# A change to a kernel

A Trainium2 kernel in raw Bass. Each change is traced through the code before it is run; then its result is given, and at the end why.

## The inputs

From the reference program:

~~~python
D_MODEL = 1024
BATCH = 1
SEQ = 256
DEPTH = 2
DEC_BATCH = 8
DEC_SEQ = 1
PAST_LEN = 2048
PAGE_SIZE = 128
GDN_HEAD_DIM = 128
GDN_HEADS = D_MODEL // GDN_HEAD_DIM
GDN_DK = GDN_HEAD_DIM
GDN_DV = GDN_HEAD_DIM
GDN_CONV = 4
GDN_CHUNK = 64
GDN_QK_W = GDN_HEADS * GDN_DK
GDN_V_W = GDN_HEADS * GDN_DV
GDN_CONV_CH = 2 * GDN_QK_W + GDN_V_W
GDN_IN_COLS = GDN_CONV_CH + GDN_V_W + 2 * GDN_HEADS
SC_WIDTH = 3
D_FF = ((8 * D_MODEL // 3) + 255) // 256 * 256
N_EXPERTS = 8
TOP_K = 2
D_FF_EXPERT = 7 * D_MODEL // 2
N_EVEN_LAYERS = (DEPTH + 1) // 2
N_ODD_LAYERS = DEPTH // 2
ALPHA = (2.0 * DEPTH) ** 0.25
BETA_INIT = (8.0 * DEPTH) ** -0.25
LN_EPS = 1e-5
NORM_EPS = 1e-6
kernel_name = 'hybrid_gdn_shortconv_moe_step'
_drawn_inputs = setup_inputs
def setup_inputs(seed: int = 0) -> dict:
    key = jax.random.key(seed)
    ks = jax.random.split(key, 24)
    nrm = lambda k, shape, s: jax.random.normal(k, shape, jnp.float32) * s
    dt = jnp.exp(jax.random.uniform(ks[9], (N_EVEN_LAYERS, GDN_HEADS), jnp.float32,
                                    minval=math.log(1e-3), maxval=math.log(1e-1)))
    return {
        'x_prompt': nrm(ks[0], (BATCH, SEQ, D_MODEL), 1.0),
        'x_sample': nrm(ks[1], (DEC_BATCH, DEC_SEQ, D_MODEL), 1.0),
        'state_gdn_S': nrm(ks[2], (N_EVEN_LAYERS, DEC_BATCH, GDN_HEADS, GDN_DK, GDN_DV), 0.1),
        'state_gdn_conv': nrm(ks[3], (N_EVEN_LAYERS, DEC_BATCH, GDN_CONV - 1, GDN_CONV_CH), 1.0),
        'state_sconv': nrm(ks[4], (N_ODD_LAYERS, DEC_BATCH, SC_WIDTH - 1, D_MODEL), 1.0),
        'ln_g': 1.0 + nrm(ks[5], (DEPTH, 2, D_MODEL), 0.02),
        'ln_b': nrm(ks[6], (DEPTH, 2, D_MODEL), 0.02),
        'gdn_w_in': nrm(ks[7], (N_EVEN_LAYERS, D_MODEL, GDN_IN_COLS), D_MODEL ** -0.5),
        'gdn_conv_w': nrm(ks[8], (N_EVEN_LAYERS, GDN_CONV, GDN_CONV_CH), GDN_CONV ** -0.5),
        'gdn_a_log': jnp.log(jax.random.uniform(ks[10], (N_EVEN_LAYERS, GDN_HEADS), jnp.float32,
                                                minval=1.0, maxval=16.0)),
        'gdn_dt_bias': dt + jnp.log(-jnp.expm1(-dt)),
        'gdn_norm_w': 1.0 + nrm(ks[11], (N_EVEN_LAYERS, GDN_DV), 0.02),
        'gdn_w_out': nrm(ks[12], (N_EVEN_LAYERS, GDN_V_W, D_MODEL), GDN_V_W ** -0.5 * BETA_INIT),
        'sc_w_in': nrm(ks[13], (N_ODD_LAYERS, D_MODEL, 3 * D_MODEL), D_MODEL ** -0.5),
        'sc_conv_w': nrm(ks[14], (N_ODD_LAYERS, SC_WIDTH, D_MODEL), SC_WIDTH ** -0.5),
        'sc_w_out': nrm(ks[15], (N_ODD_LAYERS, D_MODEL, D_MODEL), D_MODEL ** -0.5 * BETA_INIT),
        'ffn_w_gu': nrm(ks[16], (N_EVEN_LAYERS, D_MODEL, 2 * D_FF), D_MODEL ** -0.5),
        'ffn_w_down': nrm(ks[17], (N_EVEN_LAYERS, D_FF, D_MODEL), D_FF ** -0.5 * BETA_INIT),
        'moe_w_router': nrm(ks[18], (N_ODD_LAYERS, D_MODEL, N_EXPERTS), D_MODEL ** -0.5),
        'moe_w_gu': nrm(ks[19], (N_ODD_LAYERS, N_EXPERTS, D_MODEL, 2 * D_FF_EXPERT), D_MODEL ** -0.5),
        'moe_w_down': nrm(ks[20], (N_ODD_LAYERS, N_EXPERTS, D_FF_EXPERT, D_MODEL),
                          D_FF_EXPERT ** -0.5 * BETA_INIT),
    }
def setup_inputs(seed=0):
    import zlib
    import numpy as np
    out = dict(_drawn_inputs(seed))
    spreads = {}
    factors = {'gdn_norm_w': 7.139}
    for name, (base, spread) in spreads.items():
        noise = np.random.default_rng([zlib.crc32(name.encode()), seed]).standard_normal(out[name].shape)
        drawn = base * np.exp(spread * noise) if base else spread * noise
        out[name] = __import__('jax').numpy.asarray(drawn.astype(out[name].dtype))
    for name, factor in factors.items():
        out[name] = (out[name] * factor).astype(out[name].dtype)
    return out
~~~

## The kernel

This version passes the check below. Parts that the changes do not touch are left out, as marked.

~~~python
import concourse.bass as bass
from concourse import mybir
from contextlib import ExitStack
import math
D = 1024
KT = D // 128
NP, NS = 256, 8
N = NP + NS
HEADS = 8
CH = 128
NCH = NP // CH
LEVELS = 7
# ... lines 13 to 18 left out
EX = 8
FE = 3584
ALPHA = 4.0 ** 0.25
LN_EPS, NORM_EPS = 1e-5, 1e-6
SLOT = 2048
RAW, SPLIT = 7, 3
UNITS = FE // 512
EXPERT_SLOTS = 6 * UNITS
CAP = 128
TILES = -(-N // CAP)
# ... lines 29 to 34 left out
MOE0 = SCO0 + D // 256
WORDS = 53184
class Steps:
    def __init__(self, engine, semaphore, base=0):
        self.engine, self.semaphore, self.base, self.count = engine, semaphore, base, 0
# ... lines 40 to 43 left out
    def wait(self):
        self.engine.wait_ge(self.semaphore, self.base + self.count)
def hybrid_step(nc, x_prompt, x_sample, state_gdn_S, state_gdn_conv, state_sconv, ln_g, ln_b, gdn_w_in,
# ... lines 47 to 53 left out
    with ExitStack() as ctx:
        base = -(-nc.sbuf_base // 32) * 32
        ctx.enter_context(nc.sbuf_tensor("arena", [128, WORDS], F32))
        cursor = [base]
        def place(name, shape, dtype=F32, at=None):
            size = 4 * math.prod(shape[1:])
            size += -size % 32
            offset = cursor[0] if at is None else at
            if at is None:
                cursor[0] += size
            assert offset + size <= base + WORDS * 4, (name, offset + size - base)
            return nc.alloc_sbuf_tensor_at(name, shape, dtype, offset=offset)
        def sem(name):
            return ctx.enter_context(nc.semaphore(name))
        raw = place("raw", [128, RAW, SLOT])
        high = place("high", [128, SPLIT, SLOT], F32R)
        low = place("low", [128, RAW, SLOT], F32R, at=base)
        ident = place("ident", [128, 128])
# ... lines 72 to 89 left out
        region = cursor[0]
# ... lines 91 to 99 left out
        DM = place("DM", [128, NCH, HEADS, CH])
        a_at = cursor[0]
        AT = place("AT", [128, NCH, HEADS, CH])
        S = place("S", [128, HEADS, 128])
# ... lines 104 to 134 left out
        ln_at = base + WORDS * 4 - 4 * (KT * N + 3 * N) - 64
# ... lines 136 to 156 left out
        acc = place("acc", [128, 3, D], at=region + 12 * D)
        hx = place("hx", [128, 2, 512], at=region + 24 * D)
        sgx = place("sgx", [128, 2, 512], at=region + 28 * D)
        hth = place("hth", [128, 2, 512], F32R, at=region + 32 * D)
        htl = place("htl", [128, 2, 512], F32R, at=region + 36 * D)
        ysb = place("ysb", [128, D], at=region + 40 * D)
        xrow = place("xrow", [128, D], at=region + 44 * D)
        rows_a = place("rows_a", [128, 3, D], at=region + 48 * D)
        tab_at = region + 60 * D
        JOBS = EX * TILES
# ... lines 167 to 173 left out
        before = place("before", [128, EX, EX], at=tab_at + 2016)
        top = place("top", [128, 3], at=tab_at + 2272)
        total = place("total", [128, EX], at=tab_at + 2304)
        most = place("most", [128, 4], at=tab_at + 2336)
        rounds_i = place("rounds_i", [1, 2], I32, at=tab_at + 2368)
        flag = place("flag", [128, 8], at=tab_at + 2400)
# ... lines 180 to 184 left out
        row_f = place("row_f", [128, 2, 3], at=tab_at + 2880)
        row_i = place("row_i", [128, 2, 3], I32, at=tab_at + 2912)
        gate_ab = place("gate_ab", [128, 2, 3], at=tab_at + 2944)
        stats = place("stats", [128, 3, 2, 6], at=tab_at + 2976)
        moments = place("moments", [128, 3, 2], at=tab_at + 3136)
        rstd_n = place("rstd_n", [128, 3], at=tab_at + 3168)
        gbw = place("gbw", [128, KT, 2, EX], at=tab_at + 3200)
        sgb = place("sgb", [128, 2, EX], at=tab_at + 3712)
        nmr = place("nmr", [128, 3], at=tab_at + 3776)
        seat_i = place("seat_i", [128, CAP], I32, at=tab_at + 3808)
        seat = place("seat", [128, CAP], at=tab_at + 4320)
        onehot = place("onehot", [128, 3, CAP], at=region + 24 * D)
        xf = place("xf", [128, KT, CAP], at=region + 74 * D)
        vec2_g = place("vec2_g", [128, D], at=region + 52 * D)
        vec2_b = place("vec2_b", [128, D], at=region + 56 * D)
        vec_g = place("vec_g", [128, D], at=region + 66 * D)
# ... lines 201 to 207 stand in the diff
        bank = [ctx.enter_context(nc.psum_tensor(f"bank{i}", [128, 512], F32)) for i in range(8)]
        def heads(b):
            return bank[b][:, :].rearrange("p (h i) -> p h i", h=4)
        raw_in = [sem(f"raw_in{i}") for i in range(RAW)]
        high_ready, low_ready, slot_used = sem("high_ready"), sem("low_ready"), sem("slot_used")
        x_in, nat_in, small_in, vecs_in, wab_ready, dec_copied = (
            sem("x_in"), sem("nat_in"), sem("small_in"), sem("vecs_in"), sem("wab_ready"), sem("dec_copied"))
        s0_in = [sem(f"s0_in{i}") for i in range(3)]
        gate_out, gate_in = sem("gate_out"), sem("gate_in")
        sf_in = [sem(f"sf_in{i}") for i in range(2)]
        ss_out = [sem(f"ss_out{i}") for i in range(2)]
        hist_out = sem("hist_out")
        const_ready, mask_ready, pool_step = sem("const_ready"), sem("mask_ready"), sem("pool_step")
        dve_step, act_step = sem("dve_step"), sem("act_step")
        xT_psum, xh_ready, xl_ready = sem("xT_psum"), sem("xh_ready"), sem("xl_ready")
        nat_T, taps_ready, ab_psum = sem("nat_T"), sem("taps_ready"), sem("ab_psum")
        proj_out, conv_done, silu_done, tail_psum, tail_sb, tail_out = (
            sem("proj_out"), sem("conv_done"), sem("silu_done"), sem("tail_psum"), sem("tail_sb"), sem("tail_out"))
# ... lines 226 to 233 left out
        d_ready, e_ready, eg_ready, qs_ready, kk_psum, at_ready, qkp_psum, qkm_ready, tt0_ready = (
            sem("d_ready"), sem("e_ready"), sem("eg_ready"), sem("qs_ready"), sem("kk_psum"),
            sem("at_ready"), sem("qkp_psum"), sem("qkm_ready"), sem("tt0_ready"))
        nat_psum, nat_ready, p1_psum, p1_ready, dd_psum, t_ready = (
            sem("nat_psum"), sem("nat_ready"), sem("p1_psum"), sem("p1_ready"), sem("dd_psum"), sem("t_ready"))
        vn_psum, vn_ready, s_psum, s_ready, ks_psum, r_ready, o_psum = (
            sem("vn_psum"), sem("vn_ready"), sem("s_psum"), sem("s_ready"), sem("ks_psum"), sem("r_ready"), sem("o_psum"))
        osq_ready, osq_psum, osq_log, osq_inv, on_ready = (
            sem("osq_ready"), sem("osq_psum"), sem("osq_log"), sem("osq_inv"), sem("on_ready"))
        res_ready, mean_psum, xc_ready, lnsq_ready, var_psum, var_inv, var_root, scaled, x_new = (
            sem("res_ready"), sem("mean_psum"), sem("xc_ready"), sem("lnsq_ready"), sem("var_psum"), sem("var_inv"),
            sem("var_root"), sem("scaled"), sem("x_new"))
        gate_silu, h_ready, hh_ready, hl_ready = sem("gate_silu"), sem("h_ready"), sem("hh_ready"), sem("hl_ready")
        c_copied, u_ready, sy_ready, yh_ready, yl_ready = (
            sem("c_copied"), sem("u_ready"), sem("sy_ready"), sem("yh_ready"), sem("yl_ready"))
        stail_psum, stail_sb, stail_out = sem("stail_psum"), sem("stail_sb"), sem("stail_out")
        sgb_psum, nmr_ready, onehot_ready, xf_ready = (
            sem("sgb_psum"), sem("nmr_ready"), sem("onehot_ready"), sem("xf_ready"))
        logit_psum, top_ready, ex_ready, sel_ready, rank_psum, tiles_ready, xn_psum, xn_ready = (
            sem("logit_psum"), sem("top_ready"), sem("ex_ready"), sem("sel_ready"), sem("rank_psum"),
            sem("tiles_ready"), sem("xn_psum"), sem("xn_ready"))
# ... lines 255 to 261 stand in the diff
        b_in = [sem(f"b_in{i}") for i in range(3)]
        vec_in, var_ready, log_ready, rstd_ready, y_ready, y_out = (
            sem("vec_in"), sem("var_ready"), sem("log_ready"), sem("rstd_ready"), sem("y_ready"), sem("y_out"))
        def cols(w, at, n=256):
            return w[:, at:at + n].rearrange("(k p) f -> p k f", p=128)
# ... lines 267 to 276 left out
        def unit_first(u):
            return 0 if u == 0 else 4 + 6 * (u - 1)
        def down_first(u):
            return 8 + 6 * u if u < UNITS - 1 else EXPERT_SLOTS - 2
        def load(eng, n, src, before=0):
            r = n % RAW
            dst = raw[:, r, :].rearrange("p (k f) -> p k f", k=src.shape[1])
            if not isinstance(before, int) or n >= RAW:
                eng.wait_ge(slot_used, before + (n - RAW + 1))
            eng.dma_start(dst, src).then_inc(raw_in[r], 16)
        def split_high(eng, n, before=0, rounds=0):
# ... lines 288 to 291 left out
        def split_low(eng, n, before=0):
# ... lines 293 to 295 left out
        def dense_slot(pe, n, b, act_h, act_l, arrive=None, between=None):
            wh = high[:, n % SPLIT, :].rearrange("p (k f) -> p k f", k=KT)
            wl = low[:, n % RAW, :].rearrange("p (k f) -> p k f", k=KT)
            pe.wait_ge(high_ready, n + 1)
            for t in range(2):
                f = slice(128 * t, 128 * t + 128)
                out = bank[b + t][:, 0:N]
                for k in range(KT):
                    if arrive is not None and t == 0:
                        arrive(k)
                    pe.matmul(out, wh[:, k, f], act_h[:, k, :], start=k == 0, stop=False)
                    pe.matmul(out, wh[:, k, f], act_l[:, k, :], start=False, stop=False)
                    if between is not None and k % 3 != 2:
                        between(t, k - k // 3)
                if t == 0:
                    pe.wait_ge(low_ready, n + 1)
                for k in range(KT):
                    if between is not None and k in (3, 6):
                        between(t, 5 + k // 3)
                    last = pe.matmul(out, wl[:, k, f], act_h[:, k, :], start=False, stop=k == KT - 1)
# ... lines 316 to 321 stand in the diff
            return 4 * (s - 1) + 2 * c + g + 1
        def halves(block, s, second):
            return block.rearrange("p h (n t r) -> p h n t r", t=2, r=1 << s)[:, :, :, second, :]
        def packed(b, part, s):
            return bank[b][:, 256 * part:256 * part + 256].rearrange("p (h n r) -> p h n r", h=4, r=1 << s)
# ... lines 327 to 331 left out
        def _(sp_):
            sp_.dma_start(xnat[:, :, :], x_prompt[0].rearrange("(c p) d -> p c d", p=128)).then_inc(x_in, 16)
            sp_.dma_start(xsnat[:, :], x_sample[:, 0, :]).then_inc(x_in, 16)
            for n, src in enumerate(dense):
                load(sp_, n, src)
                if n == 0:
                    for j in range(TAPS - 1):
                        sp_.dma_start(taps_nat[8 * j:8 * j + 8, :], state_gdn_conv[0, :, j, :]).then_inc(nat_in, 16)
                    sp_.dma_start(taps_nat[24:28, :], gdn_conv_w[0]).then_inc(nat_in, 16)
                    sp_.dma_start(wab[:, :, :], gdn_w_in[0][:, 4 * D:4 * D + 16].rearrange("(k p) f -> p k f", p=128))\
                        .then_inc(nat_in, 16)
            tiles = sp_.alloc_register("sp_tiles")
            sp_.reg_mov(tiles, 1)
            with sp_.Fori(0, tiles) as t:
                with sp_.Fori(0, EX) as e:
                    job = t * EX + e
                    done = job * EXPERT_SLOTS
# ... lines 349 to 355 left out
                    def down(u):
                        for kh in range(2):
                            n = MOE0 + down_first(u) + kh
                            at = 512 * u + 256 * kh
                            load(sp_, n, moe_w_down[0, bass.ds(e, 1), at:at + 256, :]
                                 .rearrange("a (k p) f -> p (a k) f", p=128), before=done)
                    for u in range(UNITS):
                        gate_up(u)
                        if u == 1:
                            sp_.wait_ge(y_sb, job * 2 + 2)
                            sp_.dma_start(tok[bass.ds(job, 1), :, :].rearrange("a p d -> p (a d)"), ysb[:, :])\
                                .then_inc(y_stored, 16)
                        if u == 3:
                            sp_.wait_ge(xg_psum, job * 2 + 2)
                            sp_.wait_ge(scattered, 96)
                            sp_.dma_start(xrow[:, :], tok[bass.ds(job + 2, 1), :, :].rearrange("a p d -> p (a d)"))\
                                .then_inc(xrow_in, 16)
                        if u:
                            down(u - 1)
# ... lines 375 to 386 stand in the diff
                    sp_.dma_start(y_sample[:, 0, :], acc[0:NS, 2, :]).then_inc(y_out, 16)
                else:
                    sp_.dma_start(y_prompt[0, 128 * tt:128 * tt + 128, :], acc[:, tt, :]).then_inc(y_out, 16)
        @block.gpsimd
        def _(pool):
            step = Steps(pool, pool_step)
            pool.memset(ident[:, :], 0.0).then_inc(pool_step, 1)
# ... lines 394 to 486 left out
            for a in range(2):
                ins = pool.tensor_tensor(gbw[:, :, a, :], wr[:, :, :], vecs[:, :, 4 * a + 2:4 * a + 3].to_broadcast([128, KT, EX]),
# ... lines 489 to 503 left out
            step(pool.affine_select(out=valid[:, 2, :], in_=valid[:, 2, :], compare_op=ALU.is_ge, fill=0.0,
                                    base=NS - 1, pattern=[[0, EX]], channel_multiplier=-1))
            step(pool.affine_select(out=before[:, :, :], in_=before[:, :, :], compare_op=ALU.is_ge, fill=0.0,
                                    base=-1, pattern=[[1, EX], [-1, EX]], channel_multiplier=0))
# ... lines 508 to 517 left out
            pool.wait_ge(zero_out, 16 * (JOBS + 2))
            for c in range(2):
                for tt in range(3):
                    n_tok = 128 if tt < 2 else NS
                    pool.indirect_dma_start(
                        out=tok_rows, out_offset=bass.IndirectOffsetOnAxis(ap=row_i[0:n_tok, c, tt:tt + 1], axis=0),
                        in_=xn[0:n_tok, tt, :], in_offset=None).then_inc(scattered, 16)
            pool.wait_ge(scattered, 96)
            pool.wait_ge(tiles_ready, 1)
            final = pool.value_load(rounds_i[0:1, 1:2], min_val=EX - 1, max_val=JOBS - 1)
            def gather_rows(c, tt, to, semaphore):
                n_tok = 128 if tt < 2 else NS
                pool.indirect_dma_start(
                    out=to[0:n_tok, tt, :], out_offset=None, in_=tok_rows,
                    in_offset=bass.IndirectOffsetOnAxis(ap=row_i[0:n_tok, c, tt:tt + 1], axis=0)).then_inc(semaphore, 16)
            pool.wait_ge(y_stored, final * 16 + 16)
            step(pool.tensor_tensor(flag[:, 3:4], flag[:, 0:1], flag[:, 1:2], ALU.add))
# ... lines 535 to 544 stand in the diff
            pool.wait_ge(hist_out, 48)
            pool.wait_ge(tail_out, 32)
            for i in range(2):
                pool.wait_ge(ss_out[i], 64)
            pool.wait_ge(stail_out, 32)
        @block.scalar
        def _(act):
            step = Steps(act, act_step)
            for k in range(KT):
                act.wait_ge(xT_psum, k + 1)
                act.activation(xh[:, k, :], bank[k][:, 0:N], ACT.Copy).then_inc(xh_ready, 1)
# ... lines 556 to 560 left out
            act.activation(wabh[:, :, 32:40], wab[:, :, 8:16], ACT.Copy).then_inc(wab_ready, 1)
# ... lines 562 to 568 left out
            for n in range(OUT0):
                act.wait_ge(slot_used, n + 1)
                for t in range(2):
                    f = 2 * n + t
                    src = bank[2 * (n % 2) + t][:, 0:N]
# ... lines 574 to 652 left out
            for i in range(4):
                c, g = i // 2, i % 2
                act.wait_ge(nat_psum, 4 + i + 1)
                for h in range(4):
                    ins = act.activation(Vn[:, c, 4 * g + h, :], heads(4 * c + 2 + g)[:, h, :], ACT.Copy,
# ... lines 658 to 660 left out
            for i in range(4):
                c, g = i // 2, i % 2
                act.wait_ge(nat_psum, 8 + i + 1)
                for h in range(4):
                    ins = act.activation(Kn[:, c, 4 * g + h, :], heads(4 * c + 2 + g)[:, h, :], ACT.Copy,
# ... lines 666 to 726 left out
            for i in range(FF // 256):
# ... lines 728 to 743 left out
                if 1 <= i <= HEADS:
                    h = i - 1
                    act.wait_ge(sf_in[h % 2], 32 * (h // 2 + 1))
                    for b in range(NS):
                        ins = act.activation(dB[:, h % 2, b, :], dB[:, h % 2, b, :], ACT.Copy, scale=kS[:, h, b:b + 1])
# ... lines 749 to 782 left out
            for tt in range(3):
                for h in range(2):
                    p = 128 if tt < 2 else NS
                    act.activation(xn[0:p, tt, 512 * h:512 * h + 512], bank[row_bank(tt, h)][0:p, :], ACT.Identity,
                                   scale=rstd_n[0:p, tt:tt + 1], bias=nmr[0:p, tt:tt + 1]).then_inc(xn_ready, 1)
            act.wait_ge(top_ready, 1)
            act.activation(gates[:, :, :], gates[:, :, :], ACT.Exp).then_inc(ex_ready, 1)
            def gathered(jobs):
                for g in range(2):
                    act.wait_ge(xf_ready, jobs * 2 + (g + 1))
# ... lines 793 to 822 stand in the diff
            act.wait_ge(log_ready, 2)
            act.activation(rstd_n[:, :], rstd_n[:, :], ACT.Exp, scale=-0.5).then_inc(rstd_ready, 1)
        @block.vector
        def _(dve):
            step = Steps(dve, dve_step)
            for k in range(KT):
                dve.wait_ge(xh_ready, k + 1)
                step(dve.tensor_copy(xres[:, k, :], bank[k][:, 0:N]))
                dve.tensor_tensor(xl[:, k, :], bank[k][:, 0:N], xh[:, k, :].bitcast(F32), ALU.subtract).then_inc(xl_ready, 1)
            for n in range(SPLIT):
                split_low(dve, n)
                if n == 0:
                    dve.wait_ge(wab_ready, 1)
                    for a in range(2):
                        ins = dve.tensor_tensor(wabl[:, :, 32 * a:32 * a + 8], wab[:, :, 8 * a:8 * a + 8],
                                                wabh[:, :, 32 * a:32 * a + 8].bitcast(F32), ALU.subtract)
                    ins.then_inc(wab_ready, 1)
# ... lines 840 to 857 left out
            def sample_conv(f0, f1):
                new, tmp = qkv[:, f0:f1, NP:N], sconv_tmp[:, f0:f1, :]
                dve.wait_ge(conv_done, f1)
                for j in range(TAPS):
# ... lines 862 to 865 left out
                    if j:
                        ins = dve.tensor_tensor(new, new, tmp, ALU.add)
# ... lines 868 to 872 left out
            def decay_exponent(c):
                for h in range(HEADS):
                    ins = dve.tensor_scalar(DM[:, c, h, :], gB[:, h, CH * c:CH * c + CH], gcol[:, c, 0, h:h + 1], 0.0,
# ... lines 876 to 880 left out
            def key_products(k):
                hs = slice(4 * k, 4 * k + 4)
# ... lines 883 to 886 left out
            def query_products(k):
                hs = slice(4 * k, 4 * k + 4)
# ... lines 889 to 891 left out
            def dec_out(i):
                for s in (2 * i, 2 * i + 1):
                    src = bank[dec_bank(s)][:, N:N + 32].rearrange("p (a h two) -> p h a two", a=2, h=8)
                    part = lambda w: w[:, :, :].rearrange("p h (a s) -> p h a s", a=2)[:, :, :, s]
                    step(dve.tensor_tensor(part(tmpS), src[:, :, :, 1], part(aS), ALU.mult))
                    ins = dve.tensor_tensor(part(osqs), src[:, :, :, 0], part(aS), ALU.mult)
# ... lines 898 to 1186 left out
            for tt in range(3):
                p = 128 if tt < 2 else NS
                ins = dve.bn_aggr(moments[0:p, tt, :], stats[0:p, tt, :, :].rearrange("p g s -> p (g s)"))
# ... lines 1190 to 1237 left out
            step(dve.tensor_scalar(first_at[:, :, :], sel[:, :, :], -65536.0, 65536.0, ALU.mult, ALU.add))
            step.wait()
            for tt in range(3):
                ins = dve.tensor_scalar(onehot[:, tt, :], seat[:, :], last_at[:, tt, 0:1], None, ALU.is_equal)
            ins.then_inc(onehot_ready, 1)
            step(dve.tensor_tensor(first_at[:, :, :], first_at[:, :, :], last_at[:, :, :], ALU.add))
            step(dve.tensor_reduce(row_f[:, 1, :], last_at[:, :, :], X, ALU.max))
            step.wait()
            step(dve.tensor_reduce(row_f[:, 0, :], first_at[:, :, :], X, ALU.min))
            step.wait()
            dve.tensor_scalar(row_i[:, :, :], row_f[:, :, :], -1.0, None, ALU.add).then_inc(rows_ready, 1)
# ... lines 1249 to 1255 stand in the diff
            dve.tensor_scalar(rounds_i[0:1, 1:2], most[0:1, 3:4], float(EX), -1.0, ALU.mult, ALU.add).then_inc(tiles_ready, 1)
            dve.wait_ge(ex_ready, 1)
            step(dve.tensor_tensor(gates[:, :, :], gates[:, :, :], sel[:, :, :], ALU.mult))
            step.wait()
            step(dve.tensor_reduce(top[:, :], gates[:, :, :], X, ALU.add))
            step.wait()
# ... lines 1262 to 1265 left out
            step(dve.tensor_tensor(gates[:, :, :], gates[:, :, :], top[:, :].rearrange("p (t o) -> p t o", o=1)
                                   .to_broadcast([128, 3, EX]), ALU.mult))
            for c, at in enumerate((first_at, last_at)):
                step(dve.tensor_tensor(at[:, :, :], at[:, :, :], row_f[:, c, :].rearrange("p (t o) -> p t o", o=1)
                                       .to_broadcast([128, 3, EX]), ALU.is_equal))
            step.wait()
            for at in (first_at, last_at):
                step(dve.tensor_tensor(at[:, :, :], at[:, :, :], gates[:, :, :], ALU.mult))
# ... lines 1274 to 1279 stand in the diff
                    for d in range(4 * g, 4 * g + 4):
                        ins = dve.tensor_scalar(xf[:, d, :], heads(2 + g)[:, d % 4, :], vecs[:, d, 2:3], vecs[:, d, 6:7],
                                                ALU.mult, ALU.add)
                    ins.then_inc(xf_ready, 1)
                for g in range(2):
                    dve.wait_ge(xgh_ready, jobs * 2 + (g + 1))
                    dve.tensor_tensor(xgl[:, 4 * g:4 * g + 4, :], xf[:, 4 * g:4 * g + 4, :], xgh[:, 4 * g:4 * g + 4, :].bitcast(F32),
                                      ALU.subtract).then_inc(xgl_ready, 1)
            gathered(0)
            for tt in range(3):
                step(dve.scalar_tensor_tensor(acc[:, tt, :], xn[:, tt, :], ALPHA, vec2_g[:, :], ALU.mult, ALU.mult))
# ... lines 1291 to 1334 stand in the diff
                step.wait()
                ins = dve.bn_aggr(moments[:, tt, :], stats[:, tt, :, :].rearrange("p g s -> p (g s)"))
                if tt == 1:
                    ins.then_inc(var_ready, 1)
                else:
                    step(ins)
# ... lines 1341 to 1343 left out
            for tt in (2, 0, 1):
                step(dve.scalar_tensor_tensor(acc[:, tt, :], acc[:, tt, :], moments[:, tt, 0:1], vec_g[:, :],
# ... lines 1346 to 1348 left out
            for tt in (2, 0, 1):
                dve.scalar_tensor_tensor(acc[:, tt, :], acc[:, tt, :], rstd_n[:, tt:tt + 1], vec_b[:, :],
                                         ALU.mult, ALU.add).then_inc(y_ready, 1)
        @block.tensor
        def _(pe):
            pe.wait_ge(const_ready, 5)
            pe.wait_ge(x_in, 32)
            idn = ident[:, :]
# ... lines 1357 to 1589 left out
            for n in range(DOWN0, SCI0):
                wh = high[:, n % SPLIT, :].rearrange("p (k f) -> p k f", k=2)
                wl = low[:, n % RAW, :].rearrange("p (k f) -> p k f", k=2)
                pe.wait_ge(high_ready, n + 1)
                f = 2 * (n - DOWN0)
                for d in range(KT):
                    ds = slice(128 * d, 128 * d + 128)
# ... lines 1597 to 1600 left out
                for d in range(KT):
                    ds = slice(128 * d, 128 * d + 128)
# ... lines 1603 to 1627 left out
            def row_tiles(k):
                h = k // 4
                for tt in range(3):
                    n_tok = 128 if tt < 2 else NS
# ... lines 1632 to 1650 left out
            for tt in range(3):
                n_tok = 128 if tt < 2 else NS
# ... lines 1653 to 1665 left out
            def transpose_rows(jobs):
                pe.wait_ge(xrow_in, jobs * 16)
                for g in range(2):
                    for d in range(4):
                        ds = slice(512 * g + 128 * d, 512 * g + 128 * d + 128)
                        last = pe.transpose(heads(2 + g)[:, d, :], xrow[:, ds], idn)
# ... lines 1672 to 1674 left out
            for g in range(2):
                for d in range(4 * g, 4 * g + 4):
                    for tt in range(3):
                        n_tok = 128 if tt < 2 else NS
                        last = pe.matmul(heads(2 + g)[:, d % 4, :], xn[0:n_tok, tt, 128 * d:128 * d + 128], onehot[0:n_tok, tt, :],
                                         start=tt == 0, stop=tt == 2)
# ... lines 1681 to 1749 stand in the diff
_OUTS = [(1, 256, 1024), (8, 1, 1024), (1, 1, 8, 128, 128), (1, 8, 8, 128, 128), (1, 1, 3, 3072), (1, 8, 3, 3072),
         (1, 1, 2, 1024), (1, 8, 2, 1024)]
def kernel(**inputs):
    import numpy as _np
    import concourse.bacc as _bacc
    from concourse import mybir as _mybir
# ... lines 1756 to 1767 left out
~~~

## The check

Each version is built for the chip and then run in the instruction-level simulator with its race detector on. The run must end, and the outputs must be finite and agree with the reference within bounds. A version can fail by a data race, a semaphore race, a deadlock, NaN or inf, wrong values, a read of memory that it has not written, or a refusal by the build. The simulator fills memory that was never written with NaN and refuses most reads of bytes that still belong to an earlier tile.

## Change 1, to the kernel above

~~~diff
--- before.py
+++ after.py
@@ -201,7 +201,11 @@
         vec_b = place("vec_b", [128, D], at=region + 70 * D)
         xgh = place("xgh", [128, KT, CAP], F32R, at=xs_at)
         xgl = place("xgl", [128, KT, CAP], F32R, at=xs_at + 4 * D)
-        rows_b = place("rows_b", [128, 3, D], at=base + 2 * 4 * SLOT)
+        rows_b = place("rows_b", [128, 3, D], at=region + 78 * D)
+        final_oh = place("final_oh", [128, 3, CAP], at=region + 90 * D)
+        final_ohT = place("final_ohT", [128, N], at=tab_at + 4864)
+        seat_b = place("seat_b", [128, 3], at=region + 90 * D + 1536)
+        gate_bm = place("gate_bm", [128, 3], at=region + 90 * D + 1568)
         zeros = place("zeros", [128, 256], at=zeros_at)
         tok = nc.dram_tensor("tok", [JOBS + 2, CAP, D], F32).ap()
         tok_rows = tok.rearrange("j p d -> (j p) d")
@@ -255,7 +259,7 @@
         rows_ready, zero_out, scattered, xrow_in, xg_psum, xgh_ready, xgl_ready, acc_ready = (
             sem("rows_ready"), sem("zero_out"), sem("scattered"), sem("xrow_in"), sem("xg_psum"), sem("xgh_ready"),
             sem("xgl_ready"), sem("acc_ready"))
-        y_last = sem("y_last")
+        oh_ready, ohT_psum, ohT_ready, yrow_psum = sem("oh_ready"), sem("ohT_psum"), sem("ohT_ready"), sem("yrow_psum")
         sgx_ready, hx_ready, ht_psum, hth_ready, htl_ready, y_sb, y_stored, a_in = (
             sem("sgx_ready"), sem("hx_ready"), sem("ht_psum"), sem("hth_ready"), sem("htl_ready"), sem("y_sb"),
             sem("y_stored"), sem("a_in"))
@@ -316,6 +320,8 @@
             last.then_inc(slot_used, 1)
         def row_bank(tt, h):
             return 4 + tt if h == 0 else (0, 1, 7)[tt]
+        def final_bank(tt):
+            return (2, 6, 0)[tt]
         def dec_bank(b):
             return (1, 0, 3, 2)[b % 4]
         def order(s, c, g):
@@ -375,12 +381,6 @@
                     down(UNITS - 1)
                 sp_.wait_ge(tiles_ready, 1)
                 sp_.reg_load(tiles, rounds_i[0:1, 0:1])
-            final = sp_.value_load(rounds_i[0:1, 1:2], min_val=EX - 1, max_val=JOBS - 1)
-            for i in range(SPLIT):
-                load(sp_, MOE0 + EXPERT_SLOTS + i, moe_w_down[0, 0, 256 * i:256 * i + 256, :].rearrange("(k p) f -> p k f", p=128),
-                     before=final * EXPERT_SLOTS)
-            sp_.wait_ge(y_sb, final * 2 + 4)
-            sp_.dma_start(tok[bass.ds(final + 1, 1), :, :].rearrange("a p d -> p (a d)"), ysb[:, :]).then_inc(y_last, 16)
             for tt in (2, 0, 1):
                 sp_.wait_ge(y_ready, 1 + (0 if tt == 2 else tt + 1))
                 if tt == 2:
@@ -535,10 +535,6 @@
             step.wait()
             for tt in (2, 0, 1):
                 gather_rows(0, tt, rows_a, a_in)
-            pool.wait_ge(y_sb, final * 2 + 4)
-            step(pool.tensor_tensor(flag[:, 3:4], flag[:, 0:1], flag[:, 1:2], ALU.add))
-            step.wait()
-            pool.wait_ge(y_last, 16)
             for tt in (2, 0, 1):
                 gather_rows(1, tt, rows_b, b_in[tt])
             pool.wait_ge(y_out, 48)
@@ -793,30 +789,33 @@
                     act.activation(xgh[:, 4 * g:4 * g + 4, :], xf[:, 4 * g:4 * g + 4, :], ACT.Copy).then_inc(xgh_ready, 1)
             gathered(0)
             act.wait_ge(tiles_ready, 1)
-            tiles = act.value_load(rounds_i[0:1, 0:1], min_val=1, max_val=TILES)
-            with act.Fori(0, tiles) as t:
-                with act.Fori(0, EX) as e:
-                    job = t * EX + e
-                    done, rounds = job * EXPERT_SLOTS, job * (16 * EXPERT_SLOTS // RAW)
-                    units = job * UNITS
-                    def hidden_T(u):
-                        act.wait_ge(ht_psum, units + (u + 1))
-                        act.activation(hth[:, u % 2, :], bank[6 + u % 2][:, :], ACT.Copy).then_inc(hth_ready, 1)
-                    for i in range(EXPERT_SLOTS):
-                        for u in range(UNITS):
-                            if i == unit_first(u) + 1:
-                                act.wait_ge(slot_used, done + (MOE0 + i + 1))
-                                act.activation(sgx[:, u % 2, :], bank[2 * (u % 2)][:, :], ACT.Silu).then_inc(sgx_ready, 1)
-                                if u:
-                                    hidden_T(u - 1)
-                        if i == EXPERT_SLOTS - 3:
-                            hidden_T(UNITS - 1)
+            final = act.value_load(rounds_i[0:1, 1:2], min_val=EX - 1, max_val=JOBS - 1)
+            def expert(job, last):
+                done, rounds = job * EXPERT_SLOTS, job * (16 * EXPERT_SLOTS // RAW)
+                units = job * UNITS
+                def hidden_T(u):
+                    act.wait_ge(ht_psum, units + (u + 1))
+                    act.activation(hth[:, u % 2, :], bank[6 + u % 2][:, :], ACT.Copy).then_inc(hth_ready, 1)
+                for i in range(EXPERT_SLOTS):
+                    for u in range(UNITS):
+                        if i == unit_first(u) + 1:
+                            act.wait_ge(slot_used, done + (MOE0 + i + 1))
+                            act.activation(sgx[:, u % 2, :], bank[2 * (u % 2)][:, :], ACT.Silu).then_inc(sgx_ready, 1)
+                            if u:
+                                hidden_T(u - 1)
+                    if i == EXPERT_SLOTS - 3:
+                        hidden_T(UNITS - 1)
+                        if not last:
                             gathered(job + 1)
-                        if i == EXPERT_SLOTS - 1:
-                            act.wait_ge(slot_used, done + (MOE0 + i + 1))
-                            act.wait_ge(y_stored, job * 16 + 16)
-                            act.activation(ysb[:, 0:512], bank[4][:, :], ACT.Copy).then_inc(y_sb, 1)
+                    if i == EXPERT_SLOTS - 1:
+                        act.wait_ge(slot_used, done + (MOE0 + i + 1))
+                        act.wait_ge(y_stored, job * 16 + 16)
+                        act.activation(ysb[:, 0:512], bank[4][:, :], ACT.Copy).then_inc(y_sb, 1)
+                    if not last or i + SPLIT < EXPERT_SLOTS:
                         split_high(act, MOE0 + i + SPLIT, done, rounds)
+            with act.Fori(0, final) as job:
+                expert(job, False)
+            expert(final, True)
             act.preload_act_table_set("natural_log")
             act.wait_ge(var_ready, 2)
             act.activation(rstd_n[:, :], moments[:, :, 1], ACT.Ln, bias=eps[:, 1:2]).then_inc(log_ready, 1)
@@ -1249,7 +1248,7 @@
             step(dve.tensor_scalar(most[:, 1:2], most[:, 0:1], float(CAP), 1.0, ALU.is_gt, ALU.add))
             step(dve.tensor_scalar(most[:, 2:3], most[:, 0:1], float(2 * CAP), None, ALU.is_gt))
             step.wait()
-            step(dve.tensor_tensor(most[0:1, 3:4], most[0:1, 1:2], most[0:1, 2:3], ALU.add))
+            step(dve.tensor_tensor(most[:, 3:4], most[:, 1:2], most[:, 2:3], ALU.add))
             step.wait()
             step(dve.tensor_copy(rounds_i[0:1, 0:1], most[0:1, 3:4]))
             step.wait()
@@ -1274,6 +1273,11 @@
             step.wait()
             for c, at in enumerate((first_at, last_at)):
                 step(dve.tensor_reduce(gate_ab[:, c, :], at[:, :, :], X, ALU.add))
+            step(dve.scalar_tensor_tensor(seat_b[:, :], most[:, 3:4].to_broadcast([128, 3]), -float(EX * CAP), row_f[:, 1, :],
+                                          ALU.mult, ALU.add))
+            step.wait()
+            step(dve.scalar_tensor_tensor(gate_bm[:, :], seat_b[:, :], 0.5, gate_ab[:, 1, :], ALU.is_lt, ALU.mult))
+            step(dve.tensor_scalar(seat_b[:, :], seat_b[:, :], float(CAP), None, ALU.add))
             def gathered(jobs):
                 for g in range(2):
                     dve.wait_ge(xg_psum, jobs * 2 + (g + 1))
@@ -1291,44 +1295,65 @@
             step.wait()
             for tt in range(3):
                 step(dve.scalar_tensor_tensor(acc[:, tt, :], vec2_b[:, :], ALPHA, acc[:, tt, :], ALU.mult, ALU.add))
-            tiles = dve.value_load(rounds_i[0:1, 0:1], min_val=1, max_val=TILES)
-            with dve.Fori(0, tiles) as t:
-                with dve.Fori(0, EX) as e:
-                    job = t * EX + e
-                    done, units = job * EXPERT_SLOTS, job * UNITS
-                    def hidden_T(u):
-                        dve.wait_ge(hth_ready, units + (u + 1))
-                        dve.tensor_tensor(htl[:, u % 2, :], bank[6 + u % 2][:, :], hth[:, u % 2, :].bitcast(F32),
-                                          ALU.subtract).then_inc(htl_ready, 1)
-                    for i in range(EXPERT_SLOTS):
-                        for u in range(UNITS):
-                            if i == unit_first(u) + 1 and u:
-                                hidden_T(u - 1)
-                            if i == unit_first(u) + 3:
-                                dve.wait_ge(slot_used, done + (MOE0 + i + 1))
-                                dve.wait_ge(sgx_ready, units + (u + 1))
-                                dve.tensor_tensor(hx[:, u % 2, :], sgx[:, u % 2, :], bank[2 * (u % 2) + 1][:, :],
-                                                  ALU.mult).then_inc(hx_ready, 1)
-                        if i == EXPERT_SLOTS - 3:
-                            hidden_T(UNITS - 1)
+            final = dve.value_load(rounds_i[0:1, 1:2], min_val=EX - 1, max_val=JOBS - 1)
+            def add_rows(rows, gate, tt):
+                p = 128 if tt < 2 else NS
+                step.wait()
+                step(dve.scalar_tensor_tensor(acc[0:p, tt, :], rows[0:p, tt, :], gate, acc[0:p, tt, :], ALU.mult, ALU.add))
+            def expert(job, last):
+                done, units = job * EXPERT_SLOTS, job * UNITS
+                def hidden_T(u):
+                    dve.wait_ge(hth_ready, units + (u + 1))
+                    dve.tensor_tensor(htl[:, u % 2, :], bank[6 + u % 2][:, :], hth[:, u % 2, :].bitcast(F32),
+                                      ALU.subtract).then_inc(htl_ready, 1)
+                for i in range(EXPERT_SLOTS):
+                    for u in range(UNITS):
+                        if i == unit_first(u) + 1 and u:
+                            hidden_T(u - 1)
+                        if i == unit_first(u) + 3:
+                            dve.wait_ge(slot_used, done + (MOE0 + i + 1))
+                            dve.wait_ge(sgx_ready, units + (u + 1))
+                            dve.tensor_tensor(hx[:, u % 2, :], sgx[:, u % 2, :], bank[2 * (u % 2) + 1][:, :],
+                                              ALU.mult).then_inc(hx_ready, 1)
+                    if i == EXPERT_SLOTS - 3:
+                        hidden_T(UNITS - 1)
+                        if not last:
                             gathered(job + 1)
-                        if i == EXPERT_SLOTS - 1:
-                            dve.wait_ge(slot_used, done + (MOE0 + i + 1))
-                            dve.wait_ge(y_stored, job * 16 + 16)
-                            dve.tensor_copy(ysb[:, 512:1024], bank[5][:, :]).then_inc(y_sb, 1)
+                        else:
+                            dve.wait_ge(ohT_psum, 1)
+                            dve.tensor_copy(final_ohT[:, :], bank[2][:, 0:N]).then_inc(ohT_ready, 1)
+                    if i == EXPERT_SLOTS - 1:
+                        dve.wait_ge(slot_used, done + (MOE0 + i + 1))
+                        dve.wait_ge(y_stored, job * 16 + 16)
+                        dve.tensor_copy(ysb[:, 512:1024], bank[5][:, :]).then_inc(y_sb, 1)
+                    if not last or i + SPLIT < EXPERT_SLOTS:
                         split_low(dve, MOE0 + i + SPLIT, done)
-            dve.wait_ge(a_in, 48)
-            step.wait()
-            for tt in (2, 0, 1):
+                    if last and i == 2:
+                        for tt in range(3):
+                            ins = dve.tensor_scalar(final_oh[:, tt, :], seat[:, :], seat_b[:, tt:tt + 1], None, ALU.is_equal)
+                        ins.then_inc(oh_ready, 1)
+                    if last and i in (20, 22, 24):
+                        tt = (2, 0, 1)[(i - 20) // 2]
+                        p = 128 if tt < 2 else NS
+                        dve.wait_ge(a_in, 48)
+                        add_rows(rows_a, gate_ab[0:p, 0, tt:tt + 1], tt)
+                    if last and i in (26, 28, 30):
+                        tt = (2, 0, 1)[(i - 26) // 2]
+                        p = 128 if tt < 2 else NS
+                        dve.wait_ge(b_in[tt], 16)
+                        add_rows(rows_b, gate_bm[0:p, tt:tt + 1], tt)
+            with dve.Fori(0, final) as job:
+                expert(job, False)
+            step.wait()
+            expert(final, True)
+            for i, tt in enumerate((2, 0, 1)):
                 p = 128 if tt < 2 else NS
-                step(dve.scalar_tensor_tensor(acc[0:p, tt, :], rows_a[0:p, tt, :], gate_ab[0:p, 0, tt:tt + 1],
-                                              acc[0:p, tt, :], ALU.mult, ALU.add))
-            for tt in (2, 0, 1):
-                p = 128 if tt < 2 else NS
-                dve.wait_ge(b_in[tt], 16)
                 step.wait()
-                step(dve.scalar_tensor_tensor(acc[0:p, tt, :], rows_b[0:p, tt, :], gate_ab[0:p, 1, tt:tt + 1],
-                                              acc[0:p, tt, :], ALU.mult, ALU.add))
+                for g in range(2):
+                    dve.wait_ge(yrow_psum, 2 * i + g + 1)
+                    at = acc[0:p, tt, 512 * g:512 * g + 512]
+                    step(dve.scalar_tensor_tensor(at, bank[final_bank(tt) + g][0:p, :], gate_ab[0:p, 1, tt:tt + 1], at,
+                                                  ALU.mult, ALU.add))
                 step.wait()
                 for g in range(2):
                     step(dve.bn_stats(stats[:, tt, g, :], acc[:, tt, 512 * g:512 * g + 512]))
@@ -1681,69 +1706,84 @@
                 last.then_inc(xg_psum, 1)
             keep_running(20, 6)
             pe.wait_ge(tiles_ready, 1)
-            tiles = pe.value_load(rounds_i[0:1, 0:1], min_val=1, max_val=TILES)
-            with pe.Fori(0, tiles) as t:
-                with pe.Fori(0, EX) as e:
-                    job = t * EX + e
-                    done, units = job * EXPERT_SLOTS, job * UNITS
-                    def gate_or_up(u, w):
-                        out = bank[2 * (u % 2) + w][:, :]
-                        if u >= 2:
-                            pe.wait_ge(sgx_ready if w == 0 else hx_ready, units + (u - 1))
-                        for kh in range(2):
-                            n = MOE0 + unit_first(u) + 2 * w + kh
-                            wh = high[:, n % SPLIT, :].rearrange("p (k f) -> p k f", k=4)
-                            wl = low[:, n % RAW, :].rearrange("p (k f) -> p k f", k=4)
-                            pe.wait_ge(high_ready, done + (n + 1))
-                            for k in range(4):
-                                pe.matmul(out, xgh[:, 4 * kh + k, :], wh[:, k, :], start=kh + k == 0, stop=False)
-                                pe.matmul(out, xgl[:, 4 * kh + k, :], wh[:, k, :], start=False, stop=False)
-                            pe.wait_ge(low_ready, done + (n + 1))
-                            for k in range(4):
-                                last = pe.matmul(out, xgh[:, 4 * kh + k, :], wl[:, k, :], start=False, stop=kh == 1 and k == 3)
-                            last.then_inc(slot_used, 1)
-                    def transpose_hidden(u):
-                        pe.wait_ge(hx_ready, units + (u + 1))
-                        if u >= 2:
-                            pe.wait_ge(htl_ready, units + (u - 1))
-                        for q in range(4):
-                            last = pe.transpose(bank[6 + u % 2][:, 128 * q:128 * q + 128], hx[:, u % 2, 128 * q:128 * q + 128], idn)
-                        last.then_inc(ht_psum, 1)
-                    def down(u):
-                        pe.wait_ge(hth_ready, units + (u + 1))
-                        pe.wait_ge(htl_ready, units + (u + 1))
-                        if u == 0:
-                            pe.wait_ge(y_sb, job * 2 + 2)
-                        for kh in range(2):
-                            n = MOE0 + down_first(u) + kh
-                            wh = high[:, n % SPLIT, :].rearrange("p (k f) -> p k f", k=2)
-                            wl = low[:, n % RAW, :].rearrange("p (k f) -> p k f", k=2)
-                            pe.wait_ge(high_ready, done + (n + 1))
-                            for k in range(2):
-                                hs = slice(256 * kh + 128 * k, 256 * kh + 128 * k + 128)
-                                for src in (hth, htl):
-                                    for g in range(2):
-                                        pe.matmul(bank[4 + g][:, :], src[:, u % 2, hs], wh[:, k, 512 * g:512 * g + 512],
-                                                  start=u + kh + k == 0 and src is hth, stop=False)
-                            pe.wait_ge(low_ready, done + (n + 1))
-                            for k in range(2):
-                                hs = slice(256 * kh + 128 * k, 256 * kh + 128 * k + 128)
+            final = pe.value_load(rounds_i[0:1, 1:2], min_val=EX - 1, max_val=JOBS - 1)
+            def expert(job, last_job):
+                done, units = job * EXPERT_SLOTS, job * UNITS
+                def gate_or_up(u, w):
+                    out = bank[2 * (u % 2) + w][:, :]
+                    if u >= 2:
+                        pe.wait_ge(sgx_ready if w == 0 else hx_ready, units + (u - 1))
+                    for kh in range(2):
+                        n = MOE0 + unit_first(u) + 2 * w + kh
+                        wh = high[:, n % SPLIT, :].rearrange("p (k f) -> p k f", k=4)
+                        wl = low[:, n % RAW, :].rearrange("p (k f) -> p k f", k=4)
+                        pe.wait_ge(high_ready, done + (n + 1))
+                        for k in range(4):
+                            pe.matmul(out, xgh[:, 4 * kh + k, :], wh[:, k, :], start=kh + k == 0, stop=False)
+                            pe.matmul(out, xgl[:, 4 * kh + k, :], wh[:, k, :], start=False, stop=False)
+                        pe.wait_ge(low_ready, done + (n + 1))
+                        for k in range(4):
+                            last = pe.matmul(out, xgh[:, 4 * kh + k, :], wl[:, k, :], start=False, stop=kh == 1 and k == 3)
+                        last.then_inc(slot_used, 1)
+                def transpose_hidden(u):
+                    pe.wait_ge(hx_ready, units + (u + 1))
+                    if u >= 2:
+                        pe.wait_ge(htl_ready, units + (u - 1))
+                    for q in range(4):
+                        last = pe.transpose(bank[6 + u % 2][:, 128 * q:128 * q + 128], hx[:, u % 2, 128 * q:128 * q + 128], idn)
+                    last.then_inc(ht_psum, 1)
+                def down(u):
+                    pe.wait_ge(hth_ready, units + (u + 1))
+                    pe.wait_ge(htl_ready, units + (u + 1))
+                    if u == 0:
+                        pe.wait_ge(y_sb, job * 2 + 2)
+                    for kh in range(2):
+                        n = MOE0 + down_first(u) + kh
+                        wh = high[:, n % SPLIT, :].rearrange("p (k f) -> p k f", k=2)
+                        wl = low[:, n % RAW, :].rearrange("p (k f) -> p k f", k=2)
+                        pe.wait_ge(high_ready, done + (n + 1))
+                        for k in range(2):
+                            hs = slice(256 * kh + 128 * k, 256 * kh + 128 * k + 128)
+                            for src in (hth, htl):
                                 for g in range(2):
-                                    last = pe.matmul(bank[4 + g][:, :], hth[:, u % 2, hs], wl[:, k, 512 * g:512 * g + 512],
-                                                     start=False, stop=u == UNITS - 1 and kh + k == 2)
-                            last.then_inc(slot_used, 1)
-                    pe.wait_ge(xgh_ready, job * 2 + 2)
-                    pe.wait_ge(xgl_ready, job * 2 + 2)
-                    for u in range(UNITS):
-                        gate_or_up(u, 0)
-                        if u:
-                            transpose_hidden(u - 1)
-                        gate_or_up(u, 1)
-                        if u:
-                            down(u - 1)
-                    transpose_hidden(UNITS - 1)
+                                    pe.matmul(bank[4 + g][:, :], src[:, u % 2, hs], wh[:, k, 512 * g:512 * g + 512],
+                                              start=u + kh + k == 0 and src is hth, stop=False)
+                        pe.wait_ge(low_ready, done + (n + 1))
+                        for k in range(2):
+                            hs = slice(256 * kh + 128 * k, 256 * kh + 128 * k + 128)
+                            for g in range(2):
+                                last = pe.matmul(bank[4 + g][:, :], hth[:, u % 2, hs], wl[:, k, 512 * g:512 * g + 512],
+                                                 start=False, stop=u == UNITS - 1 and kh + k == 2)
+                        last.then_inc(slot_used, 1)
+                pe.wait_ge(xgh_ready, job * 2 + 2)
+                pe.wait_ge(xgl_ready, job * 2 + 2)
+                for u in range(UNITS):
+                    gate_or_up(u, 0)
+                    if u:
+                        transpose_hidden(u - 1)
+                    gate_or_up(u, 1)
+                    if u:
+                        down(u - 1)
+                transpose_hidden(UNITS - 1)
+                if not last_job:
                     transpose_rows(job + 1)
-                    down(UNITS - 1)
+                else:
+                    pe.wait_ge(oh_ready, 1)
+                    for tt in range(3):
+                        n_tok = 128 if tt < 2 else NS
+                        last = pe.transpose(bank[2][:, 128 * tt:128 * tt + n_tok], final_oh[0:n_tok, tt, :], ident[0:n_tok, 0:n_tok])
+                    last.then_inc(ohT_psum, 1)
+                down(UNITS - 1)
+            with pe.Fori(0, final) as job:
+                expert(job, False)
+            expert(final, True)
+            pe.wait_ge(ohT_ready, 1)
+            pe.wait_ge(y_sb, final * 2 + 4)
+            for i, tt in enumerate((2, 0, 1)):
+                n_tok = 128 if tt < 2 else NS
+                for g in range(2):
+                    pe.matmul(bank[final_bank(tt) + g][0:n_tok, :], final_ohT[:, 128 * tt:128 * tt + n_tok],
+                              ysb[:, 512 * g:512 * g + 512], start=True, stop=True).then_inc(yrow_psum, 1)
 _INS = ['x_prompt', 'x_sample', 'state_gdn_S', 'state_gdn_conv', 'state_sconv', 'ln_g', 'ln_b', 'gdn_w_in',
         'gdn_conv_w', 'gdn_a_log', 'gdn_dt_bias', 'gdn_norm_w', 'gdn_w_out', 'sc_w_in', 'sc_conv_w', 'sc_w_out',
         'ffn_w_gu', 'ffn_w_down', 'moe_w_router', 'moe_w_gu', 'moe_w_down']
~~~

### Trace

1. Hunks in order.
   - Placement: `rows_b` moves from `base + 2 * 4 * SLOT` to region+78D. New are `final_oh` (90D), `final_ohT` (tab_at+4864), `seat_b` and `gate_bm`.
   - Semaphores: `y_last` goes; `oh_ready`, `ohT_psum`, `ohT_ready`, `yrow_psum` come.
   - `final_bank` gives 2, 6, 0.
   - SP loses three trailing loads and the store of the final y.
   - Pool loses its wait on `y_sb` and on `y_last` before gathering `rows_b`.
   - ACT, DVE and PE replace the double loop by `Fori(0, final)` plus one unrolled last job.
   - DVE writes `most[:, 3:4]` on all partitions, computes `seat_b` and `gate_bm`, and adds rows inside the last job.
   - PE transposes `final_oh` into bank 2, then multiplies it with `ysb` into six banks.

2. Space. `xf` ends at 74D + 8·128·4 = 78D, so `rows_b` is 78D to 90D. `final_oh` takes 1536 bytes; `seat_b` follows at +1536 and `gate_bm` at +1568, 32 bytes apart for 12 bytes each. `seat` ends at tab_at+4832; `final_ohT` is 4864 + 1056 = 5920, below the 6144 where `vec_g` starts at 66D. Which earlier tensors occupied 78D to 92D depends on left-out lines, as do `region` and `xs_at`; the arena sum cannot be formed.

3. Job count. SP still runs `tiles` × 8 jobs, and `rounds_i[0:1, 1:2]` is 8·most − 1. So `final` + 1 equals SP's job count: most = 1 gives jobs 0..6 in the loop and 7 unrolled. Job order t·EX + e is just the single index.

4. Slots in the last job. EXPERT_SLOTS = 42. Splits prepare i+3, under `if not last or i + SPLIT < EXPERT_SLOTS`, so the last is i = 38 for slot 41. PE uses 0..41. Previously, splits for 42..44 needed SP's three extra loads; both ends are gone together, so no split waits on a missing load.

5. Does DVE load `final` before it is written? The value now comes from `rounds_i[0:1, 1:2]`, whose writer increments `tiles_ready` rather than the step semaphore, and DVE never waits on `tiles_ready`. Later DVE steps, however, are waited on several times before the load (the `step.wait()` among the `acc` steps). The Trainium skill's PSUM page gives the VectorE queue as strict FIFO, and the awaited steps are issued after that writer, so their completion covers it. ACT and PE wait on `tiles_ready` outright.

6. Seat arithmetic. `row_i` is `row_f` − 1, and job j's x rows sit in `tok[j+1]` (SP loads `tok[job + 2]` for the next job). Hence a seat r of job j has value 128(j+1) + r + 1, and expert 0's comparison with `seat` makes `seat` 129 + r. For the final job j+1 = 8·most, so `seat_b` = `row_f` − 1024·most = r+1, in 1..128; any other job gives ≤ 0. `gate_bm` keeps the gate only when below 0.5, then `seat_b` + 128 is 129 + r or at most 128. The match with `seat` is exact for final-job tokens and absent otherwise. Only the maximum seat can be in the final job, as a token's two experts differ and so its two seats are in different jobs, so `rows_a` needs no change.

7. Is `most[:, 3:4]` the same on each partition? `most[:, 1:2]` and `[:, 2:3]` are written on all partitions already from `most[:, 0:1]`; how that column is filled is left out. Each read is at least of written bytes.

8. DVE ordering. `gate_ab` and `seat_b` precede a `step.wait()` before `gate_bm`. The in-place `seat_b` + 128 follows a read of it on the same engine, with no wait between: write after read. `step.wait()` stands before `expert(final, True)`, so `final_oh` reads a finished `seat_b`. The looped `expert` body prints no step call, so the static step count holds.

9. Early gather. Pool waits `y_stored >= final * 16 + 16`; SP makes one store per job, so that is all final+1 stores, the last being y of job final−1 into `tok[final]`. Rows of `tok[final+1]` hold scattered x or zeros: finite, and multiplied by `gate_bm` = 0. SP no longer writes `tok[final+1]`, so the removed `y_last` wait has nothing left to order. The removed `y_sb` wait guarded `rows_b` in the raw slots; the new address does not touch them.

10. Can DVE stall forever at i = 20 on `a_in` 48 or at 26 on `b_in`? Pool's gathers need SP's store at u = 1, which needs `y_sb >= 2·final + 2`, given by job final−1. SP's loads up to that point need only slots used early in the job. At u = 3 SP also needs `xg_psum >= 2·final + 2`: two initially plus two for each of `final` `transpose_rows` calls. Met; the extra `xrow` load lands unread.

11. End of last job. `unit_first(6)` = 34; down(5) uses 38, 39 and down(6) uses 40, 41. PE does down(5), `transpose_hidden(6)`, waits `oh_ready` (set by DVE at i = 2), transposes, increments `ohT_psum`, then down(6). DVE at i = 39 does `hidden_T(6)`, then waits `ohT_psum`. Slots 40 and 41 were split at i = 37 and 38, which need only slots 37 and 38 used. No cycle.

12. Bank 2 when transposed into: u = 5 used banks 2 and 3. `transpose_hidden(6)` waits hx of u = 6, which follows hx of u = 5 on DVE, which waited `sgx_ready` for u = 5; both readers are finished. The outputs at columns 0, 128, 256 (8 wide) fill exactly N = 264, all read by the copy.

13. Final matmuls. PE waits `ohT_ready` and `y_sb >= 2·final + 4`: 2 initial plus 2 for each of final+1 jobs. Banks 0, 1 were consumed before hx of u = 6; bank 2 by the copy; bank 3 by hx of u = 5; 6 and 7 by htl, on which down(6) waited. Each output is one 512-column bank with its own start. Operands are fp32 in SBUF: `final_ohT` [128 seats, n_tok] against `ysb` [128, 512]. Empty seats carry finite y.

14. DVE's waits `2 * i + g + 1` match PE's order 2, 0, 1, two each. Reading one bank while PE writes the next is different banks. The two halves of `acc` are disjoint, and `step.wait()` precedes `bn_stats`. ACT's log waits `var_ready`.

15. Weighing. Counts, banks and seat arithmetic all close. The riskiest access is the new home of `rows_b`, `seat_b` and `gate_bm` above region+78D. `rows_b` is written only after `y_stored` for the final job, which orders it behind the engines; `seat_b` and `gate_bm` are written earlier, with former tenants unseen. For `rows_b` contents the line `step(dve.scalar_tensor_tensor(gate_bm[:, :], seat_b[:, :], 0.5, ...` closes the stale rows. The forecast is a pass.

Verdict before the run: it passes the check (chance of passing: 77 in 100).

### Result

The version passed the check. It also gave the right result on a Trainium2 chip.

## Why change 1 passed

A near version failed with a data race:

~~~text
RaceCondition: Single-core race (core 0)
WRITE(rows_b_170) without proper synchronization with prior op WRITE(final_oh_171) which is DVE instruction #1156, but this WRITE is only synchronized with DVE instructions through #1151. The current op is SDMA packets on SWDGE queue 0 (qPoolDynamic) engines 0,1,2,3,4,5,6,7,8,9,10,11,12,13,14,15 (#97 on engine 0).
[cut]
~~~

From that version to this one:

~~~diff
--- before.py
+++ after.py
@@ -203,8 +203,8 @@
         xgl = place("xgl", [128, KT, CAP], F32R, at=xs_at + 4 * D)
         rows_b = place("rows_b", [128, 3, D], at=region + 78 * D)
-        final_oh = place("final_oh", [128, 3, CAP], at=ln_at)
-        final_ohT = place("final_ohT", [128, N], at=ln_at + 2 * D)
-        seat_b = place("seat_b", [128, 3], at=ln_at + 4 * D)
-        gate_bm = place("gate_bm", [128, 3], at=ln_at + 4 * D + 32)
+        final_oh = place("final_oh", [128, 3, CAP], at=region + 90 * D)
+        final_ohT = place("final_ohT", [128, N], at=tab_at + 4864)
+        seat_b = place("seat_b", [128, 3], at=region + 90 * D + 1536)
+        gate_bm = place("gate_bm", [128, 3], at=region + 90 * D + 1568)
         zeros = place("zeros", [128, 256], at=zeros_at)
         tok = nc.dram_tensor("tok", [JOBS + 2, CAP, D], F32).ap()
~~~

The tightest place is the early gather into `rows_b`. Pool waits only for `pool.wait_ge(y_stored, final * 16 + 16)`. SP's matching store waits for `y_sb` at 2·final + 2, which DVE and ACT reach at the end of job final − 1. DVE writes `final_oh` in the last job at `i == 2`, and nothing printed makes Pool wait for that. The gather and that write may therefore run in either order, and only separate bytes keep them apart.

`rows_b` is 3·1024·4 bytes, or 12D, so it fills region + 78D to 90D. `final_oh = place("final_oh", [128, 3, CAP], at=region + 90 * D)` begins where it ends and takes 1536 bytes. `seat_b` and `gate_bm` follow at + 1536 and + 1568, and `final_ohT` sits in the table area.

The near version had the same `rows_b` but put `final_oh` at `ln_at`. Its message names the pair: the SWDGE write of `rows_b` against DVE #1156 on `final_oh`, with synchronization only through #1151. So `final_oh` at `ln_at` overlapped `rows_b`; the exact offset cannot be formed, because `WORDS` is measured from `base` and `region` is not printed as a number. The rule that overlapping, unordered writes are a race comes from the message.

The trace in hindsight. Step 2 decided it: `xf` ends at 78D, `rows_b` runs to 90D and `final_oh` starts there. The trace never tested the gather against `final_oh`, the pair that raced in the near version.

Step 15 is false: "which orders it behind the engines". That wait covers DVE only through its `ysb` copy of job final − 1, not the `final_oh` write of the last job.

Step 13 is false: "Banks 0, 1 were consumed before hx of u = 6". That hx is itself the reader of bank 1; its `hx_ready` wait still covers the bank.

Steps 2, 7 and 15 left former tenants and the fill of `most[:, 0:1]` to left-out lines. The simulator's pass settles these for the inputs run, and the chip gave the right result.

To carry over. When a change moves a DMA gather earlier by dropping waits, find the last instruction the remaining wait covers on each engine, then check in bytes that no tensor read or written after that point, except behind a wait for the gather, shares the gather's destination.
